# A change to a kernel

A Trainium2 kernel in Tile. Each change is traced through the code before it is run; then its result is given, and at the end why.

## The inputs

From the reference program:

~~~python
D_MODEL = 1024
BATCH = 1
SEQ = 1024
DEPTH = 2
CTX_LEN = 256
GRID_W = 64
N_MIXERS = 3
MIXER_POOL = 0
MIXER_ATTN = 1
MIXER_RET = 2
POOL_WINDOWS = (2, 4, 8, 16)
POOL_GROUP = D_MODEL // 4
ATTN_HEADS = 8
ATTN_KV_HEADS = 2
ATTN_HEAD_DIM = D_MODEL // ATTN_HEADS
ATTN_GROUP = ATTN_HEADS // ATTN_KV_HEADS
Q_BLOCK = 128
ROPE_THETA = 10000.0
RET_HEADS = 4
RET_DK = D_MODEL // RET_HEADS
RET_DV = 2 * D_MODEL // RET_HEADS
RET_CHUNK = 128
D_FF = 2816
CONV_WIDTH = 3
EPS = 1e-6
kernel_name = 'hybrid_pool_gqa_retention_convffn_dit'
_drawn_inputs = setup_inputs
def setup_inputs(seed: int = 0) -> dict:
    key = jax.random.key(seed)
    ks = jax.random.split(key, 22)
    n_pool, n_attn, n_ret = _layer_counts()
    d = D_MODEL
    def nrm(k, shape):
        return jax.random.normal(k, shape, jnp.float32)
    def w(k, shape, fan_in, gain=1.0):
        return nrm(k, shape) * (gain * fan_in ** -0.5)
    def ones_noise(k, shape):
        return 1.0 + 0.05 * nrm(k, shape)
    decay_base = jnp.asarray(np.log(2.0 ** (5 + np.arange(RET_HEADS)) - 1.0).astype(np.float32))
    return {
        'x': nrm(ks[0], (BATCH, SEQ, d)),
        'c': nrm(ks[1], (BATCH, d)),
        'ctx': nrm(ks[2], (BATCH, CTX_LEN, d)),
        'c_ctx': nrm(ks[3], (d,)),
        'ada_w': w(ks[4], (DEPTH, d, 6 * d), d, 0.5),
        'ada_b': 0.01 * nrm(ks[5], (DEPTH, 6 * d)),
        'norm_w': ones_noise(ks[6], (DEPTH, 2, d)),
        'pool_w': w(ks[7], (n_pool, 4, POOL_GROUP, POOL_GROUP), POOL_GROUP),
        'pool_b': 0.01 * nrm(ks[8], (n_pool, d)),
        'pool_scale': ones_noise(ks[9], (n_pool, d)),
        'attn_w_qkv': w(ks[10], (n_attn, d, (ATTN_HEADS + 2 * ATTN_KV_HEADS) * ATTN_HEAD_DIM), d),
        'attn_q_gain': ones_noise(ks[11], (n_attn, ATTN_HEAD_DIM)),
        'attn_k_gain': ones_noise(ks[12], (n_attn, ATTN_HEAD_DIM)),
        'attn_w_o': w(ks[13], (n_attn, ATTN_HEADS * ATTN_HEAD_DIM, d), ATTN_HEADS * ATTN_HEAD_DIM),
        'ret_w_in': w(ks[14], (n_ret, d, 2 * RET_HEADS * RET_DK + 2 * RET_HEADS * RET_DV), d),
        'ret_decay_logit': decay_base[None, None, :] + 0.1 * nrm(ks[15], (n_ret, 2, RET_HEADS)),
        'ret_gn_w': ones_noise(ks[16], (n_ret, RET_HEADS * RET_DV)),
        'ret_w_out': w(ks[17], (n_ret, RET_HEADS * RET_DV, d), RET_HEADS * RET_DV),
        'ffn_w_up': w(ks[18], (DEPTH, d, 2 * D_FF), d),
        'ffn_conv_w': w(ks[19], (DEPTH, CONV_WIDTH, 2 * D_FF), CONV_WIDTH),
        'ffn_conv_b': 0.01 * nrm(ks[20], (DEPTH, 2 * D_FF)),
        'ffn_w_down': w(ks[21], (DEPTH, D_FF, d), D_FF),
    }
def setup_inputs(seed=0):
    import zlib
    import numpy as np
    out = dict(_drawn_inputs(seed))
    spreads = {}
    factors = {'ctx': 8.0,
     'c_ctx': 3.441,
     'ada_b': 3.839,
     'pool_b': 8.0,
     'pool_scale': 3.914,
     'attn_q_gain': 8.0,
     'attn_k_gain': 8.0,
     'ffn_conv_b': 8.0}
    for name, (base, spread) in spreads.items():
        noise = np.random.default_rng([zlib.crc32(name.encode()), seed]).standard_normal(out[name].shape)
        drawn = base * np.exp(spread * noise) if base else spread * noise
        out[name] = __import__('jax').numpy.asarray(drawn.astype(out[name].dtype))
    for name, factor in factors.items():
        out[name] = (out[name] * factor).astype(out[name].dtype)
    return out
~~~

## The kernel

This version passes the check below. Parts that the changes do not touch are left out, as marked.

~~~python
from contextlib import ExitStack
import numpy as np
import concourse.bass as bass
import concourse.tile as tile
from concourse import mybir
from concourse.masks import make_identity
from concourse._compat import with_exitstack
F32 = mybir.dt.float32
F32R = mybir.dt.float32r
AF = mybir.ActivationFunctionType
ALU = mybir.AluOpType
AX = mybir.AxisListType
PSUM = bass.MemoryType.PSUM
DRAM = bass.MemoryType.DRAM
P = 128
D = 1024
KT = D // P
LAT = 1024
CTX = 256
TOK = LAT + CTX
NT = TOK // P
NLT = LAT // P
# ... lines 23 to 28 left out
GRID_W = 64
ROPE_THETA = 10000.0
WINDOWS = (2, 4, 8, 16)
SEGS = ((0, LAT), (LAT, CTX))
HEAP = 216
TM = 176
CH0 = ((0, 512), (512, 512), (1024, 256))
BAND = sum(P + w - 1 for w in WINDOWS)
# ... lines 37 to 41 left out
def _rope_table():
    pos = np.arange(LAT)
    axis = HD // 2
    inv = np.float32(ROPE_THETA) ** (-np.arange(0, axis, 2, dtype=np.float32) / np.float32(axis))
    row = (pos // GRID_W).astype(np.float32)[:, None] * inv
    col = (pos % GRID_W).astype(np.float32)[:, None] * inv
    t = np.concatenate([np.cos(row), np.cos(col), np.sin(row), np.sin(col)], axis=1)
    return np.ascontiguousarray(t.astype(np.float32))
def _band_table():
    t = np.zeros((P, BAND + EDGE), np.float32)
    p = np.arange(P)[:, None]
    o = BAND
    for g, w in enumerate(WINDOWS):
# ... lines 55 to 66 left out
def backbone(ctx: ExitStack, tc: tile.TileContext, io, out: bass.AP, dbg=None):
    nc = tc.nc
    x_in = io["x"].rearrange("b s d -> (b s) d")
    ctx_in = io["ctx"].rearrange("b s d -> (b s) d")
    ada_w = io["ada_w"]
    dram = ctx.enter_context(tc.tile_pool(name="dram", bufs=1, space=DRAM))
    x2_d = dram.tile([LAT, D], F32, name="x2_d")
    row_d = dram.tile([4, D], F32, name="row_d")
    nc.alloc_sbuf_tensor("arena", [P, HEAP * 256], F32)
    arena0 = nc.sbuf_base - HEAP * 1024
    cp = ctx.enter_context(tc.tile_pool(name="const", bufs=1))
    pp = ctx.enter_context(tc.tile_pool(name="psum", bufs=1, space=PSUM))
    ident = cp.tile([P, P], F32, name="ident")
    ones = cp.tile([P, 2, 32], F32, name="ones")
    c_t = cp.tile([P, KT, 32], F32, name="c_t")
    cols = cp.tile([P, 160], F32, name="cols")
    conv = [cp.tile([P, 4, 2 * NJ], F32, name=f"conv{l}") for l in range(2)]
    gain = cp.tile([P, 2, HD], F32, name="gain")
    mod = cp.tile([P, 2, 6, 2, KT], F32, name="mod")
    zs = cp.tile([P, KT, 2], F32, name="zs")
    mixa = cp.tile([P, 2, KT], F32, name="mixa")
    mixb = cp.tile([P, 2, KT], F32, name="mixb")
    st = cp.tile([P, 4, 16], F32, name="st")
    hs = cp.tile([P, 4, 4, 8], F32, name="hs")
    stt = cp.tile([P, 8, 4], F32, name="stt")
    placed = {}
    psum = pp.tile([P, 8 * 512], F32, name="psum")
    def at(kb, *shape, r=False):
        n, o = int(np.prod(shape)), int(round(kb * 1024))
        key = o, n, r
        if key not in placed:
            placed[key] = nc.alloc_sbuf_tensor_at(
                f"a{o}_{n}{'r' if r else ''}", [P, n], F32R if r else F32, offset=arena0 + o).ap()
        v = placed[key]
        if len(shape) == 2:
            v = v.rearrange("p (a b) -> p a b", b=shape[1])
        elif len(shape) == 3:
            v = v.rearrange("p (a b c) -> p a b c", b=shape[1], c=shape[2])
        return v
    class Ring:
        def __init__(self, items):
            self.items, self.n = list(items), 0
        def __call__(self):
            self.n += 1
            return self.items[(self.n - 1) % len(self.items)]
    def bank(b):
        return psum[:, b * 512 : (b + 1) * 512]
    tm_lat, tm_ctx = at(TM, NLT, D), at(TM + 4 * NLT, NT - NLT, D)
# ... lines 115 to 119 left out
    make_identity(nc, ident)
# ... lines 121 to 124 left out
    def split(hi, lo, src, lo_eng=None):
        nc.scalar.copy(hi, src)
        (lo_eng or nc.gpsimd).tensor_tensor(out=lo, in0=src, in1=hi.bitcast(F32), op=ALU.subtract)
    def mm3(ps, lh, ll, rh, rl, first, last):
        nc.tensor.matmul(ps, lh, rh, start=first, stop=False)
        nc.tensor.matmul(ps, lh, rl, start=False, stop=False)
        nc.tensor.matmul(ps, ll, rh, start=False, stop=last)
    def rstd_a(ss, n_mean, m, r):
        nc.vector.tensor_scalar(out=m, in0=ss, scalar1=1.0 / n_mean, scalar2=EPS, op0=ALU.mult, op1=ALU.add)
        nc.scalar.activation(r, m, AF.Sqrt)
    def rstd_b(m, r, t):
        nc.vector.reciprocal(r, r)
        nc.vector.scalar_tensor_tensor(out=t, in0=m, scalar=-0.5, in1=r, op0=ALU.mult, op1=ALU.mult)
        nc.vector.tensor_tensor(out=t, in0=t, in1=r, op=ALU.mult)
        nc.vector.scalar_tensor_tensor(out=r, in0=t, scalar=1.5, in1=r, op0=ALU.add, op1=ALU.mult)
    def rstd_from(ss, n_mean, m, r, t):
        rstd_a(ss, n_mean, m, r)
        rstd_b(m, r, t)
    ctx.enter_context(tc.manual_schedule())
    todo = []
    def on(t, *fns):
        for fn in fns:
# ... lines 147 to 170 stand in the diff
        nc.sync.dma_start(tm(i), src)
        if i == 2:
            nc.sync.dma_start(bands[0], io["band"][:, 0:BAND])
            nc.sync.dma_start(edges, io["band"][:, BAND : BAND + EDGE])
        if i == 4:
            nc.sync.dma_start(rcc[0:8], io["c"].rearrange("b (k p) -> (b k) p", p=P))
            nc.sync.dma_start(rcc[8:16], io["c_ctx"].rearrange("(k p) -> k p", p=P))
    def rows_load():
        nc.sync.dma_start(r0[0:48], ada_b_rows(io, 0))
        nc.sync.dma_start(r0[48:80], io["norm_w"].rearrange("l s (k p) -> (l s k) p", p=P))
        nc.sync.dma_start(r0[80:88], io["pool_b"].rearrange("l (k p) -> (l k) p", p=P))
        nc.sync.dma_start(r0[88:96], io["pool_scale"].rearrange("l (k p) -> (l k) p", p=P))
    def rows_load2():
        nc.sync.dma_start(r1[0:48], ada_b_rows(io, 1))
        for l in range(2):
            nc.sync.dma_start(rc[2 * l][0:88], io["ffn_conv_w"][l, 0:2].rearrange("t (k p) -> (t k) p", p=P))
            nc.sync.dma_start(rc[2 * l + 1][0:44], io["ffn_conv_w"][l, 2].rearrange("(k p) -> k p", p=P))
            nc.sync.dma_start(rc[2 * l + 1][44:88], io["ffn_conv_b"][l].rearrange("(k p) -> k p", p=P))
        nc.sync.dma_start(gain[:, 0], io["attn_q_gain"].partition_broadcast(P).rearrange("p a b -> p (a b)"))
        nc.sync.dma_start(gain[:, 1], io["attn_k_gain"].partition_broadcast(P).rearrange("p a b -> p (a b)"))
    loads, loaded, used = [], {}, set()
    units0 = (1, 2, 0, 4, 3, 5)
    tenant = {}
    def queue(key, kb, fn):
        loads.append((tenant.get(kb), fn))
        tenant[kb] = key
    def pump(key=None):
        used.add(key)
        while loads and loads[0][0] in used:
            loads.pop(0)[1]()
    def queue_ada(n, kb):
        def fn():
# ... lines 203 to 212 stand in the diff
            nc.sync.dma_start(pwr[:, g], io["pool_w"][0, g].rearrange("(k p) c -> p k c", p=P))
    adab = [cols[:, 16:64], cols[:, 112:160]]
    normw = cols[:, 64:96].rearrange("p (l s k) -> p l s k", l=2, s=2)
    poolb = cols[:, 96:104]
    poolscale = cols[:, 104:112]
    def rows_in(src, a, b):
        pt, n = one(), b - a
        nc.tensor.transpose(pt[:, 0:n], src[0:n], ident[0:n, 0:n])
        nc.vector.tensor_copy(cols[:, a:b], pt[:, 0:n])
    def silu_c():
        nc.scalar.activation(c_t[:, :, 0], cols[:, 0:8], AF.Silu)
        nc.scalar.activation(c_t[:, :, 1], cols[:, 8:16], AF.Silu)
    def rows_in2():
        pt = bank(6)
        nc.tensor.transpose(pt[:, 0:48], r1[0:48], ident[0:48, 0:48])
        nc.vector.tensor_copy(cols[:, 112:160], pt[:, 0:48])
        for l in range(2):
            pt = bank(6)
            nc.tensor.transpose(pt[:, 0:88], rc[2 * l][0:88], ident[0:88, 0:88])
            nc.tensor.transpose(pt[:, 88:176], rc[2 * l + 1][0:88], ident[0:88, 0:88])
            nc.vector.tensor_copy(conv[l], pt[:, 0:176].rearrange("p (t k) -> p t k", t=4))
    def to_row(src, n, r, ps, stg):
        nc.tensor.transpose(ps[0 : n * KT, 0:P], src, ident)
        nc.vector.tensor_copy(stg[0 : n * KT], ps[0 : n * KT, 0:P])
        nc.sync.dma_start(row_d[r : r + n].rearrange("s (k p) -> (s k) p", p=P), stg[0 : n * KT])
    def row_in(dst, r):
        nc.sync.dma_start(dst, row_d[r : r + 1].partition_broadcast(P).rearrange("p a b -> p (a b)"))
    def ada_mm(n):
        wt, k, ps = loaded.pop(n), n % KT, bank(7)[:, 0:256]
        for j in range(4):
            nc.tensor.matmul(
# ... lines 244 to 252 stand in the diff
        bias = adab[0][:, u * 8 : u * 8 + 8].rearrange("p (j b) -> p b j", b=2)
        for s in range(2):
            nc.vector.tensor_tensor(
                out=mod[:, 0, u, s].rearrange("p (j b) -> p b j", b=2), in0=ptv[:, :, :, s], in1=bias, op=ALU.add)
    def scale_cols(l, sub, streams):
        for s in range(streams):
            m = mod[:, l, 3 * sub + 1, s]
            nc.vector.scalar_tensor_tensor(
                out=m, in0=m, scalar=1.0, in1=normw[:, l, sub], op0=ALU.add, op1=ALU.mult)
    ss, mm_, rs, tt_ = (st[:, q, 0:NT] for q in range(4))
    def square(i, out_, on_act):
        if on_act:
            nc.scalar.activation(out_, tm(i), AF.Square, accum_out=ss[:, i : i + 1])
        else:
            nc.vector.scalar_tensor_tensor(
                out=out_, in0=tm(i), scalar=1.0, in1=tm(i), op0=ALU.mult, op1=ALU.mult, accum_out=ss[:, i : i + 1])
# ... lines 269 to 274 stand in the diff
            for g, w in enumerate(WINDOWS):
                n = w // 2 if v == 1 else w // 2 - 1
                q = BOFF[g] + (w // 2 - 1 if v == 1 else P)
                if n:
                    nc.gpsimd.tensor_copy(bands[v][:, q : q + n], edges[:, o : o + n])
                o += n
    def scale_band(i):
        v = 1 if i in (0, NLT) else 2 if i in (NLT - 1, NT - 1) else 0
        nc.vector.tensor_scalar(out=scaled[i], in0=bands[v], scalar1=rs[:, i : i + 1], scalar2=1.0,
                                op0=ALU.mult, op1=ALU.mult)
    def window(kt, o, n):
        g = kt // 2
        w = WINDOWS[g]
        so, sn = next((a, m) for a, m in SEGS if a <= o < a + m)
        tiles = list(range(o // P, (o + n) // P))
        tiles += [i for i in (tiles[0] - 1, tiles[-1] + 1) if so <= i * P < so + sn]
        parts = []
        for i in tiles:
            first = i * P - w // 2 + 1
            a, b = max(first, o), min(i * P + P + w // 2, o + n)
            if a < b:
                parts.append((i, a, b, BOFF[g] - first))
        ps = one()
        nc.tensor.matmul(ps[:, 0:n], zero[:, 0:P], zero[:, 0:n], start=True, stop=False)
        for q, (i, a, b, sh) in enumerate(parts):
            nc.tensor.matmul(ps[:, a - o : b - o], tm(i, kt * P, (kt + 1) * P), scaled[i][:, a + sh : b + sh],
                             start=False, stop=q == len(parts) - 1)
        hi, lo = (d[:, o : o + n] for d in dts[kt])
        split(hi, lo, ps[:, 0:n], nc.vector)
    def fold_scale(s, kt):
        g, b = divmod(kt, 2)
        hi, lo, a = pwl[s][0][:, g, b], pwl[s][1][:, g, b], mod[:, 0, 1, s, kt : kt + 1]
# ... lines 307 to 324 stand in the diff
        for g in range(4):
            for b in range(2):
                hi, lo = (d[:, i * P : (i + 1) * P] for d in dts[2 * g + b])
                mm3(ps[:, g * 256 : (g + 1) * 256], hi, lo, pwl[s][0][:, g, b], pwl[s][1][:, g, b], b == 0, b == 1)
        mixps[i] = ps
    mixps = {}
    def mix_out(i, eng):
# ... lines 332 to 338 stand in the diff
                k2 = slice(2 * g, 2 * g + 2)
# ... lines 340 to 345 stand in the diff
                for b in range(2):
                    nc.tensor.matmul(ps[:, 2 * k : 2 * k + 2], pwr[:, g, b, oc * P : (oc + 1) * P], zs[:, 2 * g + b],
                                     start=b == 0, stop=b == 1)
        psv = ps[:, 0 : 2 * KT].rearrange("p (k s) -> p k s", s=2)
# ... lines 350 to 356 stand in the diff
        square(i, xh2[i], True)
# ... lines 358 to 406 stand in the diff
            on(77, lambda i=i: norm2(i))
    on(75, lambda: rstd_of(0, 4))
    h2 = {0: (at(0, KT, 512, r=True), at(16, KT, 512, r=True)),
          512: (at(32, KT, 512, r=True), at(48, KT, 512, r=True)),
          LAT: (at(64, KT, CTX, r=True), at(72, KT, CTX, r=True))}
    hfr = Ring(at(152 + 2 * q, 512) for q in range(4))
    last = NJ - 1
    T3 = 0.648
    def ps_up(half, o, n):
        a = half * LAT + o if o < LAT else 2 * LAT + half * CTX + o - LAT
        return psum[:, a : a + n]
    class Ffn:
        def __init__(self, l, h, chunks, segs, raws, wups, wdns, ctx_fold, g_slots, cs, smalls):
            self.l, self.h, self.chunks, self.segs = l, h, chunks, segs
            self.T = sum(n for _, n in chunks)
            self.raws, self.wups, self.wdns, self.ctx_fold = raws, wups, wdns, ctx_fold
            self.g_slots, self.cs, self.small = g_slots, cs, smalls
            self.w_up = io["ffn_w_up"][l].rearrange("(k p) f -> p k f", p=P)
            self.raw, self.wd, self.g, self.c = {}, {}, {}, {}
            self.all_steps = [(half, o, n, k) for half in range(2) for o, n in chunks for k in range(KT)]
        def load(self, j, part, slot=None):
            wt = self.raws() if slot is None else slot
            if part < 2:
                c = part * DFF + j * P
# ... lines 431 to 433 left out
            self.raw[j, part] = wt
        def split_up(self, j, half):
            split(*self.wups[half], self.raw.pop((j, half)).rearrange("p (k f) -> p k f", k=KT))
        def fold(self, j):
            wt = self.raw[j, 2]
            if self.ctx_fold is not None:
                nc.gpsimd.tensor_tensor(out=self.ctx_fold, in0=wt, in1=self.g2[1], op=ALU.mult)
            nc.gpsimd.tensor_tensor(out=wt, in0=wt, in1=self.g2[0], op=ALU.mult)
        def split_down(self, j, slot=None):
            sl = slot or self.wdns()
            split(*sl[0], self.raw.pop((j, 2)))
# ... lines 445 to 451 left out
        def unit(self, j, i, half):
            gh, gl = self.g[j]
            wh, wl = self.wd[j][int(i >= NLT)]
            ps = self.small()
            c = half * 512
            mm3(ps, gh[:, i * P : (i + 1) * P], gl[:, i * P : (i + 1) * P], wh[:, c : c + 512], wl[:, c : c + 512],
                True, True)
            y = tm(i, c, c + 512)
            nc.vector.tensor_tensor(out=y, in0=y, in1=ps, op=ALU.add)
        def ident(self, j, half, a, b):
# ... lines 462 to 464 left out
        def taps(self, j, half, a, b):
# ... lines 466 to 468 left out
            def tap(t, lo, hi, d):
                nc.vector.scalar_tensor_tensor(
                    out=c[:, lo:hi], in0=ps_up(half, lo + d, hi - lo), scalar=cv[:, t, f : f + 1],
                    in1=c[:, lo:hi], op0=ALU.mult, op1=ALU.add)
# ... lines 473 to 475 left out
        def gate(self, j, a, b):
            c0, c1 = (c[:, a:b] for c in self.cs)
            nc.vector.tensor_tensor(out=c0, in0=c0, in1=c1, op=ALU.mult)
            gh, gl = self.g[j]
            split(gh[:, a:b], gl[:, a:b], c0, nc.vector)
        def conv_all(self, j, half):
            for so, sn in self.segs:
                self.ident(j, half, so, so + sn)
# ... lines 484 to 495 left out
        def block(self, j, steps, acts, units, lag):
            done = 0
            for si, s in enumerate(steps):
# ... lines 499 to 505 left out
        def steady(self, j, steps, units, lag, pops, side, single):
# ... lines 507 to 509 left out
            def add(si, fn):
                acts.setdefault(si, []).append(fn)
            add(0, lambda: self.load(j + 1, 0))
            if j:
                add(6, lambda: self.split_up(j, 1))
            add(mid, lambda: [self.load(j + 1, p) for p in (1, 2)])
            add(mid + 2, lambda: self.fold(j))
            if not single:
                add(mid + 5, lambda: self.split_down(j))
            used = 1 + max(si for si, st_ in enumerate(steps) if st_[0] == 0)
            add(max(mid + 8, used), lambda: self.split_up(j + 1, 0))
            def conv_a():
                ops = self.conv_all(j, 0)
                gap = max(1, (n - mid - 4) // (len(ops) + 1))
                for q, op in enumerate(ops):
                    add(mid + 1 + gap * (q + 1), op)
                add(mid + 2 + gap * len(ops), lambda: self.silu(0, self.T))
            if j:
                add(mid - 1, conv_a)
            for p in pops:
                add(p, lambda: side and side.pop(0)())
# ... lines 531 to 536 left out
    def hl(kb, *shape):
        n = int(np.prod(shape)) / 256
        return at(kb, *shape, r=True), at(kb + n, *shape, r=True)
    f0 = Ffn(0, h2, CH0, SEGS, raw, (hl(80, KT, P), hl(88, KT, P)), Ring([(hl(96, D), hl(104, D))]), at(156, D),
             Ring([hl(112, TOK)]), (at(122, TOK), at(127, TOK)), Ring(bank(b) for b in (5, 6, 7)))
    def play(pe, acts):
        acts = sorted(acts, key=lambda a: a[0])
# ... lines 544 to 561 left out
    def conv_acts(f, j, half, a, b, t):
        tp_ = f.taps(j, half, a, b)
        r = [(t, lambda: f.ident(j, half, a, b)), (t + 0.7, tp_[0]), (t + 1.3, tp_[1])]
        if half == 0:
            r.append((t + 2.0, lambda: f.silu(a, b)))
        return r
    co, ce = LAT, 511
    f0.g[0] = f0.g_slots()
    def queue_ffn(j, part, kb):
        queue((j, part, 0), kb, lambda: f0.load(j, part, at(kb, D)))
    for p in range(2):
        queue_ffn(0, p, raw_kb[p])
    for n in range(5 * KT, 6 * KT):
# ... lines 575 to 582 stand in the diff
    if dbg is not None:
        for i in range(NT):
            nc.sync.dma_start(dbg[0, i * P : (i + 1) * P], tm(i))
    turn_no = [0]
    def turn_h2(o, n, kt, banks):
        pt = banks()
        a = o // P
        for q in range(n // P):
            nc.tensor.transpose(pt[:, q * P : (q + 1) * P], xh2[a + q][:, kt * P : (kt + 1) * P], ident)
        s = 0 if o < LAT else 1
        sc, sh = mod[:, 0, 4, s, kt : kt + 1], mod[:, 0, 3, s, kt : kt + 1]
        hi, lo = (h[:, kt] for h in h2[o])
        f = hfr()[:, 0:n]
        nc.vector.tensor_scalar(out=f, in0=pt[:, 0:n], scalar1=sc, scalar2=sh, op0=ALU.mult, op1=ALU.add)
        nc.scalar.activation(hi, pt[:, 0:n], AF.Identity, scale=sc, bias=sh)
        eng = nc.gpsimd if turn_no[0] % 2 else nc.vector
        eng.tensor_tensor(out=lo, in0=f, in1=hi.bitcast(F32), op=ALU.subtract)
        turn_no[0] += 1
    def split_first(part):
        f0.split_up(0, part)
        pump((0, part, 0))
# ... lines 604 to 610 stand in the diff
    tp = Ring(bank(b) for b in (5, 6, 7))
    g2rows = [at(148 + 4 * s, D) for s in range(2)]
    f0.g2 = g2rows
    t3, t2 = Ring(bank(b) for b in (5, 6, 3)), Ring(bank(b) for b in (5, 6))
    turns = [(0.44, lambda kt=kt, o=o: turn_h2(o, 512, kt, t3)) for o in (0, 512) for kt in range(KT)]
    turns += [(0.22, lambda kt=kt: turn_h2(co, CTX, kt, t2)) for kt in range(KT)]
    ada5 = [(0.5, lambda k=k: ada_last(k)) for k in range(KT)]
    order = ups(f0, 0, 0) + ups(f0, 1, 0) + ups(f0, 0, 512) + ups(f0, 0, co) + ups(f0, 1, 512) + ups(f0, 1, co)
    pe = turns[:3]
    for n, item in enumerate(order):
        pe += [item] + turns[n + 3 : n + 4]
        if n % 2 and n >= 11:
            pe += ada5[(n - 11) // 2 : (n - 9) // 2]
    acts = [(0, lambda: split_first(0)), (0, lambda: split_first(1))]
    acts += [(0.1, lambda: rstd_of(4, NT))] + [(i - 2, lambda i=i: norm2(i)) for i in range(4, NT)]
    acts += conv_acts(f0, 0, 0, 0, ce, 12) + conv_acts(f0, 0, 1, 0, ce, 21)
    acts += conv_acts(f0, 0, 0, ce, LAT, 29) + conv_acts(f0, 0, 0, co, TOK, 33)
    acts += [(33, lambda: f0.split_up(1, 0)), (35, lambda: f0.fold(0)), (37, lambda: f0.split_down(0))]
    acts += conv_acts(f0, 0, 1, ce, LAT, 38) + conv_acts(f0, 0, 1, co, TOK, 41)
    acts += [(41.5, lambda: f0.gate(0, 0, LAT)), (43.5, lambda: f0.gate(0, LAT, TOK))]
    play(pe, acts)
    rows = {2: 2, 5: 3}
    accs = [at(132 + 4 * s, D) for s in range(2)]
    arow = [at(140 + 4 * q, D) for q in range(2)]
    ada_list = [(u, k) for u in range(6) for k in range(KT)]
    side = []
    def ada_load(n):
        if n < len(ada_list):
            u, k = ada_list[n]
            nc.sync.dma_start(arow[n % 2], ada_w[1, k * P : (k + 1) * P, u * D : (u + 1) * D])
    def ada_op(n):
# ... lines 642 to 644 left out
        for s in range(streams):
            acc = accs[s if streams == 2 else u % 2]
            def op(s=s, acc=acc):
                cc, wt = c_t[:, k, s : s + 1], arow[n % 2]
                if k == 0:
                    nc.vector.tensor_scalar(out=acc, in0=wt, scalar1=cc, scalar2=None, op0=ALU.mult)
                else:
                    nc.vector.scalar_tensor_tensor(out=acc, in0=wt, scalar=cc, in1=acc, op0=ALU.mult, op1=ALU.add)
                if s == streams - 1:
                    ada_load(n + 2)
            ops.append(op)
# ... lines 656 to 658 left out
    def ada_reduce(u, streams):
        av = [accs[s if streams == 2 else u % 2] for s in range(streams)]
        row = av[0][:, 0:256]
        bias = adab[1][:, u * 8 : u * 8 + 8].rearrange("p (j b) -> p b j", b=2)
        def add_up():
            ps = f0.small()[:, 0:256]
            for s, acc in enumerate(av):
                for j in range(4):
                    nc.tensor.matmul(
                        ps[32 * j : 32 * j + 32], ones[:, s], acc[:, j * 256 : (j + 1) * 256],
                        start=s == 0, stop=s == streams - 1, tile_position=(0, 32 * j))
            nc.vector.tensor_copy(row, ps)
        def turn():
            pt = f0.small()
            for b in range(2):
                nc.tensor.transpose(pt[:, b * P : (b + 1) * P], row[:, b * P : (b + 1) * P], ident)
            ptv = pt[:, 0:256].rearrange("p (b j r) -> p b j r", b=2, j=4)
            for s in range(streams):
                nc.vector.tensor_tensor(out=mod[:, 1, u, s].rearrange("p (j b) -> p b j", b=2), in0=ptv[:, :, :, s],
                                        in1=bias, op=ALU.add)
            if u in (1, 4):
                scale_cols(1, u // 3, streams)
        ops = [add_up, turn]
        if u in rows:
            ops.append(lambda: to_row(mod[:, 1, u, 0], 1, rows[u], f0.small(), av[0][:, 256 : 256 + P]))
# ... lines 684 to 688 left out
    for j in range(1, last):
        f0.steady(j, f0.all_steps, f0.units_of(j - 1), 15, (10, 13, 17, 20, 23, 46), side, True)
# ... lines 691 to 695 left out
    xh_, xf_ = at(104, D), at(108, D)
# ... lines 697 to 700 left out
    vlat, vc = at(TM + 32, NLT, KVH * HD), at(156, NT - NLT, KVH * HD)
    css = [at(158 + 0.5 * q, 2, 64) for q in range(2)]
    wraws = {}
    def wq_load(cg, q):
        wt = raw().rearrange("p (k f) -> p k f", k=2)
        nc.sync.dma_start(wt, w_qkv[:, 2 * q : 2 * q + 2, cg * 512 : (cg + 1) * 512])
        wraws[cg, q] = wt
    def wq_split(cg, q, eng=None):
        hi, lo = (w[:, 2 * q : 2 * q + 2] for w in wq[cg])
        split(hi, lo, wraws.pop((cg, q)), eng)
    def stream(i):
        return int(i >= NLT)
    def norm_a(i, xh):
        nc.scalar.activation(xh, tm(i), AF.Square, accum_out=st[:, 0, i : i + 1])
        rstd_a(st[:, 0, i : i + 1], D, st[:, 1, i : i + 1], st[:, 2, i : i + 1])
# ... lines 716 to 718 left out
    def turn_tile(i, l, sub, xh, f, hi, lo, banks, on_act=False):
        s = stream(i)
        for hf in range(2):
            pt = banks()
            for q in range(4):
                nc.tensor.transpose(pt[:, q * P : (q + 1) * P], xh[:, (4 * hf + q) * P : (4 * hf + q + 1) * P], ident)
            for q in range(4):
                kt = 4 * hf + q
                o, sc, sh = (f[:, kt * P : (kt + 1) * P], mod[:, l, 3 * sub + 1, s, kt : kt + 1],
                             mod[:, l, 3 * sub, s, kt : kt + 1])
                if on_act:
                    nc.scalar.activation(o, pt[:, q * P : (q + 1) * P], AF.Identity, scale=sc, bias=sh)
                else:
                    nc.vector.tensor_scalar(out=o, in0=pt[:, q * P : (q + 1) * P], scalar1=sc, scalar2=sh,
                                            op0=ALU.mult, op1=ALU.add)
# ... lines 734 to 746 left out
    mmb = Ring(bank(b) for b in (4, 0, 1, 2, 3))
    def project(i, cg, bank_=None):
# ... lines 749 to 751 left out
        ps = []
        def mm(k):
            if not k:
                ps.append(mmb() if bank_ is None else bank_)
            mm3(ps[0], hh[:, k], hlo[:, k], wh[:, k], wl[:, k], k == 0, k == KT - 1)
        def evac():
            if cg < 2:
                nc.scalar.copy(qk[:, 4 * cg : 4 * cg + 4].rearrange("p h d -> p (h d)"), ps[0])
            else:
                nc.scalar.copy(qk[:, HEADS:NH].rearrange("p h d -> p (h d)"), ps[0][:, 0:256])
                nc.scalar.copy(vlat[:, i] if i < NLT else vc[:, i - NLT], ps[0][:, 256:512])
        return [(T3, lambda k=k: mm(k)) for k in range(KT)] + [(0, evac)]
    def shape_qk(i, which, part):
# ... lines 765 to 770 left out
        if part == 0:
            nc.scalar.activation(tmp, qv, AF.Square)
            nc.vector.tensor_reduce(out=h_[:, 0], in_=tmp, axis=AX.X, op=ALU.add)
            rstd_a(h_[:, 0], HD, h_[:, 1], h_[:, 2])
            return
        if part == 1:
            rstd_b(h_[:, 1], h_[:, 2], h_[:, 3])
            nc.vector.tensor_tensor(out=qv, in0=qv, in1=h_[:, 2, :, None].broadcast_to([P, nh, HD]), op=ALU.mult)
        eng = nc.gpsimd if which == "q" else nc.vector
        if part == 1:
            eng.tensor_tensor(out=qv, in0=qv, in1=gain[:, int(which == "k"), None].broadcast_to([P, nh, HD]),
                              op=ALU.mult)
# ... lines 783 to 787 left out
        cosv, sinv = (css[i % 2][:, e, None].broadcast_to([P, nh, 64]).rearrange("p h (a d) -> p h a d", a=2)
                      for e in range(2))
        tv = tmp.rearrange("p h d -> p (h d)").rearrange("p (e h a d) -> p e h a d", e=2, a=2, d=32)
        nc.vector.tensor_tensor(out=tv[:, 1], in0=x2b, in1=sinv, op=ALU.mult)
        eng.tensor_tensor(out=tv[:, 0], in0=x1b, in1=sinv, op=ALU.mult)
        nc.vector.tensor_tensor(out=x2b, in0=x2b, in1=cosv, op=ALU.mult)
        nc.vector.tensor_tensor(out=x1b, in0=x1b, in1=cosv, op=ALU.mult)
        nc.vector.tensor_tensor(out=x1b, in0=x1b, in1=tv[:, 1], op=ALU.subtract)
        nc.vector.tensor_tensor(out=x2b, in0=x2b, in1=tv[:, 0], op=ALU.add)
    def turn_q(i, banks):
        for hf in range(2):
            pt = banks()
            for q in range(4):
                nc.tensor.transpose(pt[:, q * P : (q + 1) * P], qks[i % 2][:, 4 * hf + q], ident)
            nc.scalar.copy(tm(i, hf * 512, (hf + 1) * 512), pt)
    def turn_k(i):
        pt = tp()
        for q in range(KVH):
            nc.tensor.transpose(pt[:, q * P : (q + 1) * P], qks[i % 2][:, HEADS + q], ident)
        kv_ = pt[:, 0 : KVH * P].rearrange("p (h t) -> p h t", h=KVH)
        split(kth[:, :, i * P : (i + 1) * P], ktl[:, :, i * P : (i + 1) * P], kv_, nc.vector)
    nc.vector.tensor_scalar(out=gain[:, 0], in0=gain[:, 0], scalar1=HD ** -0.5, scalar2=None, op0=ALU.mult)
    u20 = f0.units_of(last - 1, (8, 9))
    u21 = f0.units_of(last, (8, 9))
    f0.g[last] = hl(64, TOK)
    def shape_acts(i, which, *times):
        n = 3 if i < NLT else 2
        return [(t, lambda p=p: shape_qk(i, which, p)) for p, t in enumerate(times[:n])]
    pe = (ups(f0, 0, co) + ups(f0, 0, 0) + ups(f0, 1, co)
          + zip_items(ups(f0, 1, 0), unit_items(f0, u20[0:4] + u21[0:4]))
          + zip_items(ups(f0, 0, 512), unit_items(f0, u20[4:12]))
          + zip_items(ups(f0, 1, 512), unit_items(f0, u20[12:20])))
    acts = (conv_acts(f0, last, 0, co, co + CTX, 3.5) + conv_acts(f0, last, 0, 0, ce, 8.2)
            + conv_acts(f0, last, 1, co, co + CTX, 10.4) + [(12.2, lambda: f0.gate(last, co, co + CTX))]
            + conv_acts(f0, last, 1, 0, ce, 20.9) + [(23.5, lambda: f0.gate(last, 0, ce))]
            + conv_acts(f0, last, 0, ce, LAT, 31.2))
    acts += [(0, lambda: f0.split_up(last, 1)), (0.5, lambda: f0.split_down(last - 1)),
             (1, lambda: f0.fold(last)), (8, lambda: f0.split_down(last, (hl(132, D), hl(140, D))))]
    acts += [(t, lambda q=q: wq_load(2, q)) for q, t in enumerate((0.6, 1.1, 3, 9))]
    acts += [(t, lambda q=q: wq_split(2, q)) for q, t in enumerate((20.9, 22, 24.5, 26.5))]
    acts += [(t, lambda q=q: wq_load(0, q)) for q, t in enumerate((27, 29, 31, 33))]
    acts += [(19.5, lambda: prep_a(8)), (22.6, lambda: prep_s(8)), (25, lambda: prep_b(8, True))]
    play(pe, acts)
    pe = (unit_items(f0, u21[4:10]) + [(0.9, lambda: prep_b(9, True))] + project(8, 2) + unit_items(f0, u21[10:16])
          + [(0.9, lambda: prep_b(0))] + unit_items(f0, u21[16:20]) + project(9, 2) + [(0.2, lambda: turn_k(8))])
    acts = conv_acts(f0, last, 1, ce, LAT, 0) + [(2.2, lambda: f0.gate(last, ce, LAT))]
# ... lines 834 to 841 left out
    for i in range(NLT):
        more = i + 1 < NLT
# ... lines 844 to 906 left out
    def turn_p(n):
        u, k = divmod(n, NT)
        pt = ptb()
# ... lines 910 to 932 left out
    acts = []
# ... lines 934 to 992 left out
    def out_half(i, half):
        oh, ol = osp[i % 2]
        ps = mmb()
# ... lines 996 to 1028 left out
    f1.raws = Ring(at(o, D) for o in (96, 100, 140, 144))
# ... lines 1030 to 1042 left out
    acts = (conv_acts(f1, last, 0, 0, ce, 5.3) + conv_acts(f1, last, 1, 0, ce, 13) + [(15.4, lambda: f1.gate(last, 0, ce))]
            + conv_acts(f1, last, 0, ce, LAT, 22.1))
    play(pe, acts)
    acts = conv_acts(f1, last, 1, ce, LAT, 0) + [(2.2, lambda: f1.gate(last, ce, LAT))]
# ... lines 1047 to 1074 left out
~~~

## The check

Each version is built for the chip and then run in the instruction-level simulator with its race detector on. The run must end, and the outputs must be finite and agree with the reference within bounds. A version can fail by a data race, a semaphore race, a deadlock, NaN or inf, wrong values, a read of memory that it has not written, or a refusal by the build. The simulator fills memory that was never written with NaN and refuses most reads of bytes that still belong to an earlier tile. Tile gives a tile its slot at its first write; tiles of one tag take their slots in the order in which the code first writes them, while other ready work may be reordered; a deadlock over slots is found when the kernel is built.

## Change 1, to the kernel above

~~~diff
--- before.py
+++ after.py
@@ -147,24 +147,20 @@
             todo.append((t, len(todo), fn))
     raw = Ring(at(160 + 4 * q, D) for q in range(4))
     dts = [(at(10 * k, TOK, r=True), at(10 * k + 5, TOK, r=True)) for k in range(KT)]
-    pwl = [(at(80 + 16 * s, 4, 2, 256, r=True), at(88 + 16 * s, 4, 2, 256, r=True)) for s in range(2)]
+    pwl = [(at(o, 4, 2, 256, r=True), at(o + 8, 4, 2, 256, r=True)) for o in (88, 120)]
     pwr = at(144, 4, 2, 256)
-    bw = 2.125
-    bands = [at(112 + bw * v, BAND) for v in range(3)]
-    scaled = [at(112 + bw * (3 + i), BAND) for i in range(NT)]
+    bands = [at(112 + 2.125 * v, BAND) for v in range(3)]
+    scaled = [at(112 + 2.125 * (3 + i), BAND) for i in range(NT)]
     edges = at(139.75, EDGE)
-    arow0 = Ring(at(140 + q, 256) for q in range(2))
-    stage, ones_t = at(142, P), at(142.5, P)
-    mixrow = [at(112 + 4 * s, D) for s in range(2)]
-    xh2 = [at(o, D) for o in (120, 124, 128, 132, 96, 100, 104, 108, 136, 116)]
-    ys = Ring(at(152 + 4 * q, D) for q in range(2))
-    r0, r1 = at(152, P), at(152.5, P)
-    rcc = at(155, P)
-    rc = [at(153 + 0.5 * q, P) for q in range(4)]
+    zero = at(152, 512, r=True)[0:1]
+    ones_t, stage, rcc, r0 = (at(156 + 0.5 * q, P) for q in range(4))
+    r1, rc = at(152, P), [at(152.5 + 0.5 * q, P) for q in range(4)]
+    arow0 = Ring(at(158 + q, 256) for q in range(2))
+    mixrow = [at(80 + 4 * s, D) for s in range(2)]
+    brow = [at(144 + 4 * s, D) for s in range(2)]
+    xh2 = [at(o, D) for o in (104, 108, 112, 116, 120, 124, 128, 132, 96, 100)]
+    ys = Ring(at(o, D) for o in (136, 140))
     one = Ring(bank(b) for b in range(7))
-    zero = at(156, 512, r=True)[0:1]
-    nc.gpsimd.memset(at(158, 512)[0:1], 0.0)
-    nc.scalar.copy(zero, at(158, 512)[0:1])
     nc.gpsimd.memset(ones_t, 1.0)
     for i in range(NT):
         src = x_in[i * P : (i + 1) * P] if i < NLT else ctx_in[(i - NLT) * P : (i - NLT + 1) * P]
@@ -203,10 +199,6 @@
             u, k = units0[n // KT], n % KT
             loaded[n] = at(kb, D)
             nc.sync.dma_start(loaded[n], ada_w[0, k * P : (k + 1) * P, u * D : (u + 1) * D])
-            if n == KT - 1:
-                pw_in()
-            if n == KT + 1:
-                rows_load2()
         queue(n, kb, fn)
     def pw_in():
         for g in range(4):
@@ -244,9 +236,13 @@
                 ps[32 * j : 32 * j + 32], c_t[:, k, :], wt[:, j * 256 : (j + 1) * 256],
                 start=k == 0, stop=k == KT - 1, tile_position=(0, 32 * j))
         pump(n)
-    def ada_out(u, pt):
+    def ada_row():
         row = arow0()
         nc.vector.tensor_copy(row, bank(7)[:, 0:256])
+        arows.append(row)
+    arows = []
+    def ada_turn(u, pt):
+        row = arows.pop()
         for b in range(2):
             nc.tensor.transpose(pt[:, b * P : (b + 1) * P], row[:, b * P : (b + 1) * P], ident)
         ptv = pt[:, 0:256].rearrange("p (b j r) -> p b j r", b=2, j=4)
@@ -269,6 +265,8 @@
     def rstd_of(a, b):
         rstd_from(ss[:, a:b], D, mm_[:, a:b], rs[:, a:b], tt_[:, a:b])
     def make_bands():
+        nc.gpsimd.memset(ys.items[1][0:1], 0.0)
+        nc.scalar.copy(zero, ys.items[1][0:1, 0:512])
         o = 0
         for v in (1, 2):
             nc.gpsimd.tensor_copy(bands[v], bands[0])
@@ -307,18 +305,22 @@
         nc.scalar.activation(hi, pwr[:, g, b], AF.Copy, scale=a)
         nc.vector.scalar_tensor_tensor(out=lo, in0=pwr[:, g, b], scalar=a, in1=hi.bitcast(F32),
                                        op0=ALU.mult, op1=ALU.subtract)
-    pairs = Ring(psum[:, q * D : (q + 1) * D] for q in range(3))
+    pairs = Ring(psum[:, q * D : (q + 1) * D] for q in range(2))
     def mix_cols():
         for s in range(2):
             nc.vector.tensor_tensor(out=mixa[:, s], in0=mod[:, 0, 2, s], in1=poolscale, op=ALU.mult)
-    def mix_row(s):
+    def mix_diag(s):
         y = ys()
         nc.vector.tensor_tensor(
             out=y.rearrange("p (k c) -> p k c", k=KT), in0=ident[:, None].broadcast_to([P, KT, P]),
             in1=mixa[:, s, :, None].broadcast_to([P, KT, P]), op=ALU.mult)
-        for c in (0, 512):
-            nc.tensor.matmul(bank(6), ones_t, y[:, c : c + 512], start=True, stop=True)
-            nc.scalar.copy(mixrow[s][:, c : c + 512], bank(6))
+        diags[s] = y
+    diags = {}
+    def mix_row(s):
+        y = diags[s]
+        for c, b in ((0, 4), (512, 5)):
+            nc.tensor.matmul(bank(b), ones_t, y[:, c : c + 512], start=True, stop=True)
+            nc.scalar.copy(mixrow[s][:, c : c + 512], bank(b))
     def mix(i):
         s = int(i >= NLT)
         ps = pairs()
@@ -332,7 +334,7 @@
         y = ys()
         nc.vector.tensor_tensor(out=y, in0=mixps.pop(i), in1=mixrow[int(i >= NLT)], op=ALU.mult)
         eng.tensor_tensor(out=tm(i), in0=tm(i), in1=y, op=ALU.add)
-    def shift_cols(ps):
+    def shift_a():
         for s in range(2):
             sh = mod[:, 0, 0, s]
             for g, w in enumerate(WINDOWS):
@@ -340,6 +342,7 @@
                 nc.vector.tensor_scalar(out=zs[:, k2, s], in0=sh[:, k2], scalar1=float(w), scalar2=1.0 / w,
                                         op0=ALU.mult, op1=ALU.mult)
             nc.vector.tensor_tensor(out=zs[:, :, s], in0=zs[:, :, s], in1=sh, op=ALU.subtract)
+    def shift_b(ps):
         for g in range(4):
             for oc in range(2):
                 k = 2 * g + oc
@@ -350,7 +353,6 @@
         for s in range(2):
             nc.vector.tensor_tensor(out=mixb[:, s], in0=psv[:, :, s], in1=poolb, op=ALU.add)
             nc.vector.tensor_tensor(out=mixb[:, s], in0=mixb[:, s], in1=mixa[:, s], op=ALU.mult)
-    brow = [at(144 + 4 * s, D) for s in range(2)]
     def add_bias(i, eng):
         eng.tensor_tensor(out=tm(i), in0=tm(i), in1=brow[int(i >= NLT)], op=ALU.add)
     def square2(i):
@@ -358,49 +360,57 @@
     def norm2(i):
         nc.vector.tensor_scalar(out=xh2[i], in0=tm(i), scalar1=rs[:, i : i + 1], scalar2=None, op0=ALU.mult)
     def arrive(n):
-        return 20.9 + 1.46 * n + 3 * (n >= KT)
-    raw_kb, early, late = (160, 164, 168, 172), (96, 100, 104, 108), (120, 124, 128, 132)
-    tenant.update({kb: "windows" for kb in late})
+        return 20.9 + 1.46 * n + 3 * (n > KT)
+    raw_kb = (160, 164, 168, 172)
+    tenant.update({kb: "windows" for kb in (112, 116)})
+    slots = 2 * (raw_kb + (80, 84, 104, 108)) + 2 * (raw_kb + (104, 108, 112, 116)) + 2 * raw_kb
     for n in range(5 * KT):
-        more = early if n < 2 * KT else late if n < 4 * KT else raw_kb
-        queue_ada(n, (raw_kb + more)[n % 8])
+        queue_ada(n, slots[n])
+        if n == 7:
+            queue("pw", None, pw_in)
     rows_load()
-    on(7, lambda: rows_in(rcc, 0, 16), silu_c)
-    on(26, lambda: rows_in(r0, 16, 112))
-    on(42, rows_in2)
-    on(8, make_bands)
+    on(8, lambda: rows_in(rcc, 0, 16), silu_c)
+    on(9, make_bands)
+    on(25, lambda: rows_in(r0, 16, 112))
     junk = Ring(at(64 + 4 * q, D) for q in range(4))
     for i in range(NT):
-        on(5 + 1.46 * i, lambda i=i: square(i, junk(), i % 3 < 2))
+        on(5 + 1.46 * i, lambda i=i: square(i, junk(), i % 2 == 0))
     on(12.8, lambda: rstd_of(0, 5))
     on(20.5, lambda: rstd_of(5, NT))
     for i in range(NT):
         on(15 if i < 5 else 22.5, lambda i=i: scale_band(i))
-    for c, (o, n) in enumerate(CH0):
-        for kt in range(KT):
-            on((15.8, 25, 38)[c] + kt * (1.15, 1.6, 0.7)[c], lambda kt=kt, o=o, n=n: window(kt, o, n))
-    on(44, lambda: pump("windows"))
+    for kt in range(KT):
+        on(15.8 + 1.4 * kt, lambda kt=kt: window(kt, 0, 512))
+        on(28 + 1.8 * kt, lambda kt=kt: window(kt, 512, 512))
+        on(42 + 0.8 * kt, lambda kt=kt: window(kt, LAT, CTX))
+    on(49, lambda: pump("windows"))
     for n in range(5 * KT):
         on(arrive(n), lambda n=n: ada_mm(n))
     for q, u in enumerate(units0[:5]):
-        on(arrive(KT * q + 7) + 0.1, lambda u=u, q=q: ada_out(u, bank(6) if q else one()))
-    on(arrive(7) + 0.2, lambda: scale_cols(0, 0, 2))
+        t = arrive(KT * q + 7) + 0.1
+        on(t, ada_row)
+        on(t + 1.3, lambda u=u, q=q: ada_turn(u, bank(6)))
+    on(arrive(7) + 1.5, lambda: scale_cols(0, 0, 2))
     for s in range(2):
         for kt in range(KT):
-            on((33.5, 48)[s] + 0.4 * kt, lambda s=s, kt=kt: fold_scale(s, kt))
-    t = arrive(15) + 0.2
-    on(t, mix_cols, lambda: mix_row(0))
-    on(54, lambda: mix_row(1))
-    t = arrive(23) + 0.2
-    on(t, lambda: shift_cols(bank(6)), lambda: to_row(mixb, 2, 0, bank(6), stage))
-    on(t + 0.1, lambda: [row_in(brow[s], s) for s in range(2)])
-    on(arrive(31) + 0.2, lambda: scale_cols(0, 1, 2))
+            on((33.5, 50)[s] + 0.4 * kt, lambda s=s, kt=kt: fold_scale(s, kt))
+    t = arrive(15) + 1.5
+    on(t, mix_cols, lambda: mix_diag(0), lambda: mix_diag(1))
+    on(t + 3, lambda: mix_row(0))
+    on(t + 7, lambda: mix_row(1))
+    t = arrive(23) + 1.5
+    on(t, shift_a)
+    on(t + 2, lambda: shift_b(bank(6)))
+    on(t + 6, lambda: to_row(mixb, 2, 0, bank(6), stage), lambda: [row_in(brow[s], s) for s in range(2)])
+    on(t + 8, rows_load2)
+    on(t + 16, rows_in2)
+    on(arrive(31) + 1.5, lambda: scale_cols(0, 1, 2))
     for n, i in enumerate((0, 1, 2, 3, 8, 9, 4, 5, 6, 7)):
-        t = 44 + 3.3 * n
+        t = 48 + 3.5 * n
         on(t, lambda i=i: mix(i))
-        t = max(t + 3, 50 + 2.4 * n)
+        t = max(t + 3, 53 + 2.4 * n)
         on(t, lambda i=i: mix_out(i, nc.gpsimd))
-        t = max(t + 3.5, 68 + 1.2 * n)
+        t = max(t + 3.5, 70 + 1.2 * n)
         on(t, lambda i=i: add_bias(i, nc.vector))
         on(t + 2, lambda i=i: square2(i))
         if i < 4:
@@ -575,8 +585,7 @@
         queue_ada(n, raw_kb[(n + 2) % 4])
     for n, (j, p) in enumerate(((0, 2), (1, 0), (1, 1), (1, 2))):
         queue_ffn(j, p, raw_kb[(n + 2) % 4])
-    raw = Ring(at(kb, D) for kb in (168, 172, 160, 164))
-    f0.raws = raw
+    raw.n += 2
     pump()
     for _, _, fn in sorted(todo, key=lambda e: e[:2]):
         fn()
@@ -604,7 +613,8 @@
     def ada_last(k):
         ada_mm(5 * KT + k)
         if k == KT - 1:
-            ada_out(5, bank(7)[:, 256:512])
+            ada_row()
+            ada_turn(5, bank(7)[:, 256:512])
             to_row(mod[:, 0, 5], 2, 0, bank(7), stage)
             for s in range(2):
                 row_in(g2rows[s], s)
~~~

### Trace

1. The hunks, in order.
 - Placement: `pwl` moves to 88..104 and 120..136 KB. `zero` and `r1` are at 152, `rc` at 152.5..154.5. `ones_t`, `stage`, `rcc`, `r0` are at 156..158 and `arow0` at 158..160. `mixrow` is at 80/84, `brow` at 144/148, `xh2` at 104..136 plus 96 and 100, and `ys` at 136/140.
 - `queue_ada`: the two nested loads go away.
 - `ada_out` becomes `ada_row` plus `ada_turn`, on bank 7 and the `pt` bank.
 - `make_bands`: gains the fill of `zero`.
 - `pairs`: two items (banks 0 to 3). `mix_row` is divided into `mix_diag` and a part on banks 4 and 5.
 - `shift_cols` becomes `shift_a` and `shift_b`.
 - Schedule: new slots, new times, `queue("pw", None, pw_in)`.
 - Tail: `raw.n += 2`, and the pair of calls in `ada_last`.

2. Do the fixed regions collide by size? BAND is 512 + 30 - 4 = 538 floats = 2152 B, within the 2176 B step. `scaled[9]` starts at 112 + 2.125*12 = 137.5 and ends near 139.6. `edges` at 139.75 holds 15 + 11 = 26 values, so it ends before 140. The memset of `ys.items[1][0:1]` at 140..144 misses it. The arena total stays 216 KB. This closes for static neighbours; regions shared over time need the schedule.

3. `zero`: written in `make_bands` at 9 by `nc.scalar.copy(zero, ys.items[1][0:1, 0:512])`, after its memset. It is read by `window` up to 42 + 0.8*7 = 47.6. `r1` and `rc` overwrite it in `rows_load2`. With arrive(23) = 20.9 + 33.58 + 3 = 57.48, t = 58.98, and the load is at 66.98. `rows_in2` follows at 74.98. Closed.

4. The load queue: `slots` has 16 + 16 + 8 = 40 entries.
 - First trip: n=0..7 use 160..172, 80, 84, 104, 108, all with tenant None. "pw" has `tenant.get(None)` = None as well, so the first `pump()` issues all nine. n=8 waits for key 0.
 - Middle: n=22 and 23 use 112 and 116, tenant "windows". Keys 14 and 15 (for n=20, 21) are used at 44.34 and 45.8, and `pump("windows")` at 49 releases n=22. `ada_mm(22)` at 56.02 finds it loaded.
 - Last: n=39 uses 172, whose tenant is 35. Closed.

5. `pwr` is loaded by the first pump. It is read by `fold_scale` at 33.5 and 50, and by `shift_b` at 60.98. `brow` overwrites it at 64.98. Closed.

6. `ada_row` copies bank 7 at arrive(8q+7) + 0.1, before the next unit's first `ada_mm`. `arows.pop()` comes 1.3 later, with one entry in the list. `ada_turn` writes and reads bank 6 within one call. Closed.

7. `pairs` with two items: mix n is at 48 + 3.5n, and the same banks return at 55 + 3.5n. `mix_out` for n=0 is at 53 and for n=1 at 55.4, before 55 and 58.5. For later n it is 51 + 3.5n. Closed.

8. `mixrow` at 80/84: n=12 and 13 are consumed at 41.42 and 42.88. The rows are written at 50.3 and 54.3. The first `mix_out` is at 53 with row 0, and `mix_out(8)` is at 65 with row 1. Closed.

9. `ys` at 136..144 against `scaled`: does the first `ys()` write come after the last window?
 - The list is sorted by `e[:2]`, so time decides program order.
 - arrive(15) = 20.9 + 21.9 + 3 = 45.8, so t = 47.3, and `mix_diag(0)` runs at 47.3.
 - The ring counter is still 0, since `ys.items[1]` does not advance it. It therefore takes item 0, 136..140, and writes all 1024 floats.
 - `on(42 + 0.8 * kt, ... window(kt, LAT, CTX))` gives 47.6 for kt=7.
 - That window reads `scaled[i][:, a + sh : b + sh]` for i = 8 and 9. `scaled[8]` covers 112 + 2.125*11 = 135.375 to 137.5, and `scaled[9]` covers 137.5 to 139.6.
 - `mix_diag(0)` has therefore replaced most of `scaled[8]` and all of `scaled[9]` with `ident` times `mixa` before the window for kt=7. Its g=3 columns, the last part of each band, lie in the overwritten bytes.
 Column tile 7 of the context stream is then pooled with diagonal values instead of bands. The contents are finite and wrong.

10. Is step 9 a race instead? The two names alias one address through `at`. The original kernel also reuses arena bytes under different names, such as ada slots over `scaled`, and passes with the race detector on. The tracking therefore orders accesses by address in program order. The vector write precedes the PE read, so the result is a clean ordered read of wrong contents.

11. `diags`: item 1 (140..144) is read by `mix_row(1)` at 54.3. The ring returns 136 to the `mix_out` at 53, after `mix_row(0)` at 50.3, and 140 at 55.4. Closed.

12. `xh2` against `pwl`. For the order (0,1,2,3,8,9,4,...), i=8 has n=4:
 - mix at 62, `mix_out` at max(65, 62.6) = 65, `add_bias` at max(68.5, 74.8) = 74.8, `square2(8)` at 76.8.
 - `square(i, xh2[i], True)` writes `xh2[8]` at 96..100.
 - i=9 has n=5: `square2(9)` at 76 + 2 = 78 writes 100..104.
 - `pwl[0][1]` is at 96..104. The last mix is n=9, i=7, at 48 + 31.5 = 79.5, with s=0, and it reads `pwl[s][1][:, g, b]` for all g.
 The low part of the weights for token tile 7 has become squares of activations. In `mm3` the product `lh` with `rl` then adds a large finite error to tokens 896..1023. This is a second, independent fault.

13. The other `xh2` slots: 104..120 are last consumed by n=28..31, at 64.78 to 69.16, and `square2(0)` is at 72. `pwl[1]` at 120..136 is last read by mix(9) at 65.5, and `xh2[4]` is written at 79.2. Closed.

14. Tail: `raw.n += 2` makes the ring begin at 168, which matches the removed ring (168, 172, 160, 164). `ada_last` calls row then turn in place. Both are equivalent.

15. Weighing. No queue stall, illegal operand or unwritten read appeared in the printed lines. Two order faults are fixed by the sorted list: `mix_diag(0)` at 47.3 before window kt=7 at 47.6, and `square2(8)`/`square2(9)` at 76.8/78 before mix(7) at 79.5. The first is met earlier. The second corrupts 128 latent rows strongly. Squares and diagonal entries are finite, so the forecast is finite outputs that miss the reference.

Verdict before the run: it gives wrong values (chance of passing: 4 in 100).

### Result

The version read memory that it had not written, or went out of bounds.

~~~text
RuntimeError: Attempt to read data for sbuf tensor a138624_538_128 (id: 59) accessed memory that's potentially conflicting with
  - a139264_1024_157 (line 98, id: 88)
~~~

## Trying a fix

Step 9 found it. `a138624_538_128` is `scaled[8]` (135.375 KB, 538 values). `a139264_1024_157` is item 0 of `ys` (136 KB), written by `mix_diag(0)` at 47.3. `window` reads at 47.6. The same early overwriting in step 12 is mended too, with two later orders.

~~~diff
--- before.py
+++ after.py
@@ -159,5 +159,5 @@
     mixrow = [at(80 + 4 * s, D) for s in range(2)]
     brow = [at(144 + 4 * s, D) for s in range(2)]
-    xh2 = [at(o, D) for o in (104, 108, 112, 116, 120, 124, 128, 132, 96, 100)]
+    xh2 = [at(o, D) for o in (120, 124, 128, 132, 104, 108, 96, 100, 112, 116)]
     ys = Ring(at(o, D) for o in (136, 140))
     one = Ring(bank(b) for b in range(7))
@@ -396,5 +396,6 @@
             on((33.5, 50)[s] + 0.4 * kt, lambda s=s, kt=kt: fold_scale(s, kt))
     t = arrive(15) + 1.5
-    on(t, mix_cols, lambda: mix_diag(0), lambda: mix_diag(1))
+    on(t, mix_cols)
+    on(t + 1, lambda: mix_diag(0), lambda: mix_diag(1))
     on(t + 3, lambda: mix_row(0))
     on(t + 7, lambda: mix_row(1))
@@ -416,5 +417,5 @@
         if i < 4:
             on(77, lambda i=i: norm2(i))
-    on(75, lambda: rstd_of(0, 4))
+    on(76, lambda: rstd_of(0, 4))
     h2 = {0: (at(0, KT, 512, r=True), at(16, KT, 512, r=True)),
           512: (at(32, KT, 512, r=True), at(48, KT, 512, r=True)),
~~~

Diagonals move to 48.3, before `mix_row(0)` at 50.3. Slots 96 and 100 pass to tiles 6 and 7, squared at 84.5 and 88, after the last mix at 79.5. Slot 120 leaves tile 4, whose turns likely outlast the `cs` write at 12. `rstd_of(0, 4)` at 76 now follows `square2(3)` at 75.6 and precedes `norm2` at 77. Space is unchanged. Left-out lines could still hide a conflict, but the printed orders close. Chance of passing: 85 in 100.

The patched version passed the check.

The patched version passed, though not run on a chip. The patch cures the fault: `mix_diag` at 48.3 follows the last `window` at 47.6. It gives up no region sharing and no part of the change, only the earlier start of the diagonals. The run tested all three hunks together, so the `xh2` order and `rstd_of(0, 4)` at 76 are not proven singly. The slot 120 reason rests on a guess at left-out lines.

## Why change 1 failed

The deciding rule is the one that the message shows: most reads through one name of bytes since taken by another are refused. Before the change `ys` lay at 152 and 156 KB, clear of every band, and its first write at 46.0 also came after the last window at 42.9.

The run showed no second fault, but the printed times hold one beyond step 12. `square2(3)` comes at max(65, 73.6) + 2 = 75.6, after `rstd_of(0, 4)` at 75, which would take the first norm's sum for tile 3. Before the change it came at 73.6.

A chip would be harmed as well. By the code, the last window would multiply by entries of `ident` times `mixa` in place of bands, so the context stream's last column tile would be wrong. Not run on a chip.

The trace in hindsight. Steps 9 and 10 found the exact pair and the order, 47.3 before 47.6, but step 10 drew the wrong kind of failure: "the result is a clean ordered read of wrong contents". It took an ordered overwrite to be a legal one and did not weigh the stated rule that the simulator "refuses most reads of bytes that still belong to an earlier tile". The message shows that this read through the old name, after a later owner has written, is refused too. In `at`, the key `o, n, r` gives each offset and size its own tensor, so the two are separate owners of the same bytes, and the read is refused before any value is compared.

Step 12's second fault holds on a recount. Its forecast of finite errors slips in the same way; it would likely be refused too (not run). The patched version lacks it, since 96 and 100 KB now go to tiles 6 and 7, squared after the last mix.

Step 15 counted two order faults and missed the late `square2(3)`. That one involves no second name, only a stale sum, so by the code it would have given wrong values for tile 3 (not run alone). Step 13 closed the remaining `xh2` slots against their former owners only. The first `cs` buffer, at 122 to 127 KB, lies over tiles 4 and 5 as change 1 placed them, and its write at 12 may precede their last turns. The lines of `play` and `ups` that would settle this are left out.

To carry over. When arena regions are shared under different names and the schedule moves, compare each new owner's first write with the old owner's last read. If the write comes first, expect this simulator to refuse most such reads rather than to report wrong values. Check moved producers against fixed consumer times too: a late sum under one name is read stale without any refusal.
